# A change to a kernel

A Trainium2 kernel in raw Bass. Each change is traced through the code before it is run; then its result is given, and at the end why.

## The inputs

From the reference program:

~~~python
D_MODEL = 1024
BATCH = 1
SEQ = 256
DEPTH = 2
D_MIX = D_MODEL
CONV_W = D_MIX // 4
CONV_K = 31
POOL_W = D_MIX // 4
POOL_WINDOWS = (2, 4, 8, 16)
POOL_G = 4
POOL_GW = POOL_W // POOL_G
HEAD_DIM = 64
ATTN_W = D_MIX // 2
N_HEADS = ATTN_W // HEAD_DIM
IDX_HEADS = 4
IDX_DIM = 64
TOPK_MAX = 256
Q_BLOCK = 128
ROPE_THETA = 10000.0
PLE_DIM = 256
EPS = 1e-6
SPLITS = (CONV_W, CONV_W, CONV_W,
          POOL_W, POOL_W,
          ATTN_W, ATTN_W, ATTN_W, ATTN_W,
          IDX_HEADS * IDX_DIM, IDX_DIM, IDX_HEADS)
D_IN = 3 * CONV_W + 2 * POOL_W + 4 * ATTN_W + IDX_HEADS * IDX_DIM + IDX_DIM + IDX_HEADS
CTX_LEN = 256
GRID_W = 64
NEG_INF = -1e30
GLA_HEADS = 6
GLA_DK = 32
GLA_DV = 64
GLA_LOWRANK = 16
GLA_TAU = 16.0
GLA_CHUNK = 16
ROPE_BASE = 10000.0
SC_WIDTH = 256
SC_GROUPS = 4
NA_HEADS = 6
NA_DH = 64
NA_WIN_ROWS = 8
NA_WIN_COLS = 16
FFN_DIM = 2816
GLA_QK = GLA_HEADS * GLA_DK
GLA_V = GLA_HEADS * GLA_DV
NA_W = NA_HEADS * NA_DH
_drawn_inputs = setup_inputs
def setup_inputs(seed=0):
    out = dict(first_inputs(seed))
    for name, value in second_inputs(seed + 1).items():
        if name != "x":
            out[name + "_2"] = value
    return out
def setup_inputs(seed=0):
    import zlib
    import numpy as np
    out = dict(_drawn_inputs(seed))
    spreads = {}
    factors = {'conv_dw_b': 4.73,
     'conv_ln_b': 8.0,
     'conv_pw_b': 5.814,
     'pool_b': 6.271,
     'gla_wg2_fw_2': 2.916,
     'gla_bg_fw_2': 8.0,
     'gla_wg2_bw_2': 2.872,
     'gla_bg_bw_2': 8.0,
     'gla_norm_g_2': 6.386,
     'sc_conv_b_2': 8.0,
     'na_rpb_2': 64.0,
     'ffn_conv_b_2': 7.119,
     'norm_ffn_g_2': 2.962}
    for name, (base, spread) in spreads.items():
        noise = np.random.default_rng([zlib.crc32(name.encode()), seed]).standard_normal(out[name].shape)
        drawn = base * np.exp(spread * noise) if base else spread * noise
        out[name] = __import__('jax').numpy.asarray(drawn.astype(out[name].dtype))
    for name, factor in factors.items():
        out[name] = (out[name] * factor).astype(out[name].dtype)
    return out
~~~

## The kernel

This version passes the check below. Parts that the changes do not touch are left out, as marked.

~~~python
from contextlib import ExitStack
import numpy as np
import concourse.bass as bass
from concourse import mybir
F32 = mybir.dt.float32
F32R = mybir.dt.float32r
ALU = mybir.AluOpType
ACT = mybir.ActivationFunctionType
AX_X = mybir.AxisListType.X
P = 128
T = 256
TC = 512
TT = T // P
D = 1024
KS = D // P
DEPTH = 2
UNIT = 1024
# ... lines 18 to 28 left out
NATIVE_FROM = Z1["pin"]
# ... lines 30 to 32 left out
ROWS1 = (2, 5, 9, 12)
# ... lines 34 to 38 left out
GH, GDK, GDV = 6, 32, 64
# ... lines 40 to 42 left out
CH = 32
# ... lines 44 to 52 left out
def param_columns():
    cols, at = {}, 0
    def add(name, n):
        nonlocal at
        cols[name] = at
        at += n
# ... lines 59 to 63 left out
    for l in range(DEPTH):
        for name, n in (("nmix", KS), ("nffn", KS), ("bada", 48), ("glag", 1), ("scw", 6), ("scbias", 2),
                        ("fw", 3 * 2 * FT), ("fb", 2 * FT)):
            add(f"{name}{l}", n)
    add("fin2", KS)
    add("cvec", 2 * KS)
# ... lines 70 to 125 stand in the diff
def build(nc, ws, prm, cc, c1, c2, xt, ptin, mat1, wgp, nab, out):
    with ExitStack() as ctx:
        sems = {}
        def S(name):
            if name not in sems:
                sems[name] = ctx.enter_context(nc.semaphore(name))
            return sems[name]
        def sb(stack, name, shape, dt=F32):
            return stack.enter_context(nc.sbuf_tensor(name, shape, dt))
# ... lines 135 to 137 left out
        RAWB = sb(ctx, "RAWB", [P, RAW, UNIT])
        WHI = sb(ctx, "WHI", [P, SPL, UNIT], F32R)
        WLO = sb(ctx, "WLO", [P, SPL, UNIT], F32R)
        CST = sb(ctx, "CST", [P, NCC])
# ... lines 142 to 148 stand in the diff
            return CST[:, a:a + n]
        def prm_col(name, i=0, n=1):
            a = PC[name] + i
            return PRM[:, a:a + n]
# ... lines 153 to 218 left out
        bank = [ctx.enter_context(nc.psum_tensor(f"bank{i}", [P, 512], F32)) for i in range(8)]
# ... lines 220 to 227 left out
        def bl(ap, n):
            return ap.unsqueeze(2).broadcast_to([ap.shape[0], ap.shape[1], n])
# ... lines 230 to 259 left out
        def state(kind, j, h):
            if j == 2:
                at = 1536 + P * kind + GDV * (h - 4)
            else:
                at = (512 * j if kind < 2 else 1024 + T * j) + T * (kind % 2) + GDV * h
            return SZ[:, at:at + GDV]
# ... lines 266 to 272 stand in the diff
            def next_tile(self):
# ... lines 274 to 278 left out
        def ends_pair(it, uc=False):
# ... lines 280 to 283 left out
        def _(sp):
            for k in range(KS // 2):
# ... lines 286 to 297 stand in the diff
        @block.gpsimd
        def _(pool):
            me = Side(pool, "pool")
            pool.dma_start(CST[:], cc).then_inc(S("ld_cst"), 16)
            nc.gpsimd.memset(CV2[:], 0.0).then_inc(S("cv_zeroed"), 1)
# ... lines 303 to 351 left out
        def _(pe):
# ... lines 353 to 357 left out
            def unit():
                u = me.u
                me.u += 1
# ... lines 361 to 384 stand in the diff
                b = me.next_tile() if b is None else b
# ... lines 386 to 388 left out
                order = list(order or range(slabs))
                for i, s in enumerate(order):
# ... lines 391 to 399 left out
                    if i % 8 == 7 and i != slabs - 1:
                        ins.then_inc(S("unit_done"), 1)
                ins.then_inc(S("unit_done"), 1)
                read_by(b, freed)
# ... lines 404 to 410 stand in the diff
                    ins = nc.tensor.matmul(bank[b][:, 0:T], RAWB[:, u % RAW, s * P:(s + 1) * P], Y1[:, s, :],
                                           start=(s == 0), stop=(s == KS - 1))
                ins.then_inc(S("unit_done"), 1)
# ... lines 414 to 467 left out
                    ins = nc.tensor.matmul(bank[4][:, 0:n], cst("ones"), sq[:, s, 0:n], start=(s == 0), stop=(s == KS - 1))
# ... lines 469 to 477 left out
                    nc.tensor.matmul(bank[4][:, 0:n], cst("ones"), sq[:, k, 0:n], start=(k == 0), stop=False)
# ... lines 479 to 481 left out
                    ins = nc.tensor.matmul(bank[4][:, 0:n], cst("ones"), sq[:, last + k, 0:n], start=False, stop=(k == 1))
                ins.then_inc(S("ms_ready"), 1)
                read_by(4, "ms_eps")
            def attention(items, score, p, pt_bank, out, uc=False, between=None):
                n = len(items)
# ... lines 487 to 497 stand in the diff
# ... lines 498 to 508 left out
                                ins = nc.tensor.transpose(bank[b][:, c0 + k * P:c0 + (k + 1) * P], p[:, j % 3, e, k * P:(k + 1) * P], cst("ident"))
# ... lines 510 to 526 left out
            for l in range(DEPTH):
# ... lines 528 to 553 left out
                def index(i):
                    qt, h, b = i // IDXH, i % IDXH, 6 + i % 2
                    nk = P * (qt + 1)
                    if b in held:
                        pe.wait_ge(*held[b])
                    ins = nc.tensor.matmul(bank[b][:, 0:nk], Z[half(h), Z1["qi"] + h // 2, qt * P:(qt + 1) * P],
                                           Z[half(h), Z1["kiwi"], 0:nk], start=True, stop=True)
                    ins.then_inc(S("idx_ready"), 1)
                    read_by(b, "idx_freed")
# ... lines 563 to 638 left out
                        ins = nc.tensor.matmul(bank[b][:, 0:T], cst("ones256"), src[:, k, :], start=(k == 0), stop=(k == 1))
# ... lines 640 to 651 left out
                def ple():
                    hi, lo = unit()
                    for j in range(4):
# ... lines 655 to 662 left out
                        ins.then_inc(S("unit_done" if j == 3 else "ple_ready"), 1)
                        read_by(b, "ple_freed")
                for t in range(NZ1):
                    b = t % 4 if t < ATTEND_FROM - 1 else t % 2
                    if t < NATIVE_FROM:
# ... lines 668 to 678 stand in the diff
# ... lines 679 to 707 left out
            for l in range(DEPTH):
# ... lines 709 to 775 left out
                            ins = nc.tensor.transpose(bank[b][:, k * P:(k + 1) * P], KX[:, j, k * P:(k + 1) * P], cst("ident"))
# ... lines 777 to 809 left out
                def gated_tile(i):
                    pe.wait_ge(S("qd_ready"), me.nth("qd_ready"))
                    for j in range(3):
                        b = 4 if j == 2 else 2 * (i % 2) + j
                        if b in held:
                            pe.wait_ge(*held[b])
                        for c in range(NCH):
                            ins = nc.tensor.matmul(bank[b][key_rows(j, c), c * P:(c + 1) * P], keys(j, c, 2 * seqs)[:, i, :],
                                                   QD[:, i % 2, j, c * P:(c + 1) * P], start=True, stop=True)
                        ins.then_inc(S("a_ready"), 1)
                        read_by(b, "am_read")
# ... lines 821 to 863 left out
                            ins = nc.tensor.matmul(bank[4][:, 6 * i + 2 * k:6 * i + 2 * k + 2], OM[:, k, i * P:(i + 1) * P], cst("blk2"),
                                                   start=True, stop=True)
# ... lines 866 to 880 left out
                for i, name in enumerate(TILES2):
# ... lines 882 to 889 left out
                    if i == 15:
# ... lines 891 to 914 stand in the diff
                    if not uc:
# ... lines 916 to 923 left out
                def end_of_gated(i):
                    if i == 0:
# ... lines 926 to 931 stand in the diff
                    return nc.tensor.matmul(bk[:, 0:nk], ZB[half(e), Z2["nq"] + pr, o + qt * P:o + (qt + 1) * P],
                                            ZB[half(e), Z2["nk"] + pr, o:TC], start=True, stop=True)
                def pv2(j, it, bk):
                    pr, qt, nk, own = it
                    o, k0 = (T, 2) if own else (0, 0)
                    for kt in range(nk // P):
                        for e in range(2):
                            h = 2 * pr + e
                            ins = nc.tensor.matmul(bk[half(e), o + qt * P:o + (qt + 1) * P],
                                                   V2[:, k0 + kt, VW + h * 64:VW + (h + 1) * 64],
# ... lines 942 to 947 stand in the diff
                    stats_behind(m, n, SQ2)
                rows(5)
                fm_side_by_side(AHEAD, n, rhs, "up_freed", "x_split")
# ... lines 951 to 960 stand in the diff
        @block.scalar
        def _(act):
            me = Side(act, "act")
            split = 0
            def A(out, in_, func=ACT.Copy, **kw):
# ... lines 966 to 992 stand in the diff
                    for c in range(n // T):
# ... lines 994 to 1001 stand in the diff
                A(ROWS[:], bank[b][:]).then_inc(S("rows_copied"), 1)
# ... lines 1003 to 1028 left out
            def softmax(items, lbuf, ptbuf, stb, scale, done, together, between=None):
# ... lines 1030 to 1052 left out
                for j in (n - 2, n - 1):
                    act.wait_ge(S("pv_done"), me.nth("pv_done"))
                    done(items[j])
# ... lines 1056 to 1073 stand in the diff
                for t in range(TT):
# ... lines 1075 to 1098 left out
                def silu(name, g0, n):
                    z = Z1[name]
                    act.wait_ge(S("z_freed"), zb + z + n)
                    for k in range(0, n, 2):
# ... lines 1103 to 1114 stand in the diff
                    if t == 5:
# ... lines 1116 to 1123 stand in the diff
                    if t == 8:
# ... lines 1125 to 1194 left out
                for m in range(KS + 2):
# ... lines 1196 to 1201 left out
                    if m >= 3 and m % 2 == 1:
# ... lines 1203 to 1210 stand in the diff
            act.wait_ge(S("pw_freed"), 2 * DEPTH)
            me.seen["z_freed"] = NZ1 * DEPTH
            for l in range(DEPTH):
                uc = l < DEPTH - 1
                n = TC if uc else T
                seqs = 2 if uc else 1
                if l == 0:
                    act.wait_ge(S("ld_ctx"), 16)
# ... lines 1219 to 1227 stand in the diff
                    for t in range(4):
# ... lines 1229 to 1287 left out
                for i in range(NFIRST, NZ2):
# ... lines 1289 to 1310 left out
                    if i == 13:
                        act.wait_ge(S("z_freed"), me.nth("z_freed", 13))
                        A(ZB[:, Z2["r"]:Z2["r"] + 3, 0:n], ZB[:, Z2["r"]:Z2["r"] + 3, 0:n], ACT.Silu).then_inc(S("rsilu_ready"), 1)
                    if i == 14:
                        for j in range(3):
                            act.wait_ge(S("kt_ready"), me.nth("kt_ready"))
                            for a, b in ((0, TC),) if uc else ((0, P), (T, TC)):
# ... lines 1318 to 1326 stand in the diff
                def end_of_gated(i):
# ... lines 1328 to 1341 left out
                        A(NHI[:, 5 + k, 0:n], OY[:, k, 0:n]).then_inc(S("xh_ready"), 1)
# ... lines 1343 to 1368 stand in the diff
                    if p >= 2:
# ... lines 1370 to 1375 left out
        def _(dve):
            me = Side(dve, "dve")
            V = nc.vector
# ... lines 1379 to 1404 stand in the diff
                    V.scalar_tensor_tensor(t, m, -0.5, g, ALU.mult, ALU.mult).then_inc(S("dve_chain"), 1)
# ... lines 1406 to 1408 left out
                    V.scalar_tensor_tensor(o, t, 1.5, g, ALU.add, ALU.mult).then_inc(S(last), 1)
                    dve.wait_ge(S(last), me.nth(last))
            def add_squares(m, n, sq):
# ... lines 1412 to 1417 left out
                V.tensor_tensor(sq[:, 0:2, 0:n], sq[:, 0:2, 0:n], sq[:, at:at + 2, 0:n], ALU.add).then_inc(S("sq_used"), 1)
# ... lines 1419 to 1421 left out
            def stats(n, ms):
                dve.wait_ge(S("ms_ready"), me.nth("ms_ready"))
                V.tensor_scalar(ms[:, 0, 0:n], bank[4][:, 0:n], EPS, None, ALU.add).then_inc(S("ms_eps"), 1)
                rsqrt(ms[:, 0, 0:n], ms[:, 2, 0:n], ms[:, 1, 0:n], ms[:, 3, 0:n])
            def split_lo(n, src, o, done, slabs=range(KS)):
# ... lines 1427 to 1438 stand in the diff
                for i in range(n + 1):
                    if i < n:
                        k, nk = i % 3, items[i][2]
                        if i >= 3:
# ... lines 1443 to 1449 stand in the diff
                        V.tensor_scalar(stb[:, k, 1, :], stb[:, k, 0, :], -scale, None, ALU.mult).then_inc(S("l_ready"), 1)
# ... lines 1451 to 1463 left out
# ... lines 1464 to 1479 stand in the diff
                rest(4)
# ... lines 1481 to 1494 left out
                def index(i):
                    qt, h = i // IDXH, i % IDXH
                    nk = P * (qt + 1)
                    dve.wait_ge(S("idx_freed"), me.nth("idx_freed"))
                    if h == 0:
                        ins = V.tensor_scalar(SC[:, qt, 0:nk], RL[:, i % 2, 0:nk], WI[:, qt, h:h + 1], None, ALU.mult)
                    else:
                        ins = V.scalar_tensor_tensor(SC[:, qt, 0:nk], RL[:, i % 2, 0:nk], WI[:, qt, h:h + 1],
                                                     SC[:, qt, 0:nk], ALU.mult, ALU.add)
                    ins.then_inc(S("rl_used"), 1)
                    dve.wait_ge(S("rl_used"), me.nth("rl_used"))
# ... lines 1506 to 1535 left out
                def attend(k):
# ... lines 1537 to 1558 left out
# ... lines 1559 to 1565 stand in the diff
# ... lines 1566 to 1572 left out
# ... lines 1573 to 1580 stand in the diff
# ... lines 1581 to 1641 left out
                for m in range(KS):
# ... lines 1643 to 1647 left out
                    V.tensor_tensor(X[:, m, 0:T], X[:, m, 0:T], PL[:, m, :], ALU.add).then_inc(S("x_new"), 1)
            stats(T, MS1)
# ... lines 1650 to 1661 stand in the diff
# ... lines 1662 to 1673 left out
            def residual(l, n, gate, units, sq):
                for m in range(KS):
                    rest(units)
                    add_squares(m, n, sq)
                    dve.wait_ge(S("unit_done"), me.u)
# ... lines 1679 to 1686 left out
            dve.wait_ge(S("x_new"), me.nth("x_new", KS * (DEPTH + 1)))
            for l in range(DEPTH):
                uc = l < DEPTH - 1
# ... lines 1690 to 1696 stand in the diff
# ... lines 1697 to 1700 left out
                def rope(t):
# ... lines 1702 to 1707 left out
                    V.tensor_tensor(z, z, AM[:, 0:T], ALU.add).then_inc(S("rope_done"), 1)
# ... lines 1709 to 1797 left out
                def masks(i):
                    def across(ap, n):
                        return ap.rearrange("p (c h t) -> p c h t", c=NCH, h=n)
                    def mask(name, n):
                        return c2v(name).rearrange("p (c t) -> p c t", c=NCH).unsqueeze(2).broadcast_to([P, NCH, n, CH])
                    four, two = AF[:, i, 0:512], AF[:, i, 512:768]
                    b = 2 * (i % 2)
                    dve.wait_ge(S("a_ready"), me.nth("a_ready"))
                    V.tensor_tensor(across(four, 4), across(bank[b][:], 4), mask("maskf", 4), ALU.mult).then_inc(S("am_read"), 1)
                    dve.wait_ge(S("a_ready"), me.nth("a_ready"))
                    V.tensor_tensor(across(AM[:], 4), across(bank[b + 1][:], 4), mask("maskb", 4), ALU.mult).then_inc(S("am_read"), 1)
                    dve.wait_ge(S("a_ready"), me.nth("a_ready"))
                    last = across(bank[4][:], 4)
                    V.tensor_tensor(across(two, 2), last[:, :, 0:2, :], mask("maskf", 2), ALU.mult)
                    V.tensor_tensor(across(OM[:, 2, 0:T], 2), last[:, :, 2:4, :], mask("maskb", 2), ALU.mult).then_inc(S("am_read"), 1)
                    dve.wait_ge(S("am_read"), me.nth("am_read", 3))
                    V.tensor_tensor(four, four, AM[:], ALU.add)
                    V.tensor_tensor(two, two, OM[:, 2, 0:T], ALU.add).then_inc(S("af_ready"), 1)
                    dve.wait_ge(S("af_ready"), me.nth("af_ready"))
# ... lines 1817 to 1868 left out
# ... lines 1869 to 1888 stand in the diff
# ... lines 1889 to 1912 left out
                softmax(items2(uc), bias2, L2, ST2, 1.0, False, end_of_gated)
                for k in range(3):
# ... lines 1915 to 1934 stand in the diff
                            j = w * FT + p
                            V.scalar_tensor_tensor(y[:, :, 1:], b[:, :, :-1], prm_col(f"fw{l}", j),
                                                   y[:, :, 1:], ALU.mult, ALU.add).then_inc(S("dve_chain"), 1)
                            dve.wait_ge(S("dve_chain"), me.nth("dve_chain"))
                            V.scalar_tensor_tensor(y[:, :, :-1], b[:, :, 1:], prm_col(f"fw{l}", 4 * FT + j),
                                                   y[:, :, :-1], ALU.mult, ALU.add).then_inc(S("up_freed"), 1)
# ... lines 1941 to 1963 left out
def tm_units(w):
    t = w.reshape(KS, P, -1).transpose(1, 0, 2)
    return [t[:, s:s + 2].reshape(P, -1) for s in range(0, KS, 2)]
# ... lines 1967 to 1980 left out
    q, k, v, lf, lb, r, sb_, sc_, sx, nq, nk, nv = o[:12]
# ... lines 1982 to 1996 left out
def constants():
    f = np.float32
    cc, c1, c2 = np.zeros((P, NCC), f), np.zeros((P, NC1), f), np.zeros((P, NC2), f)
    def put(arr, table, name, value):
        a, n = table[name]
        arr[:, a:a + n] = value
    i = np.arange(P)
    put(cc, CC, "ident", np.eye(P))
    put(cc, CC, "ones", 1.0 / D)
# ... lines 2006 to 2012 stand in the diff
            perm[d + 32, d] = -1.0
# ... lines 2014 to 2054 left out
def kernel(**inp):
# ... lines 2056 to 2059 left out
    ws = np.zeros((NU, P, UNIT), f)
    at = 0
    def put(units):
# ... lines 2063 to 2123 stand in the diff
        prm[:, PC[name]:PC[name] + vec.shape[1]] = vec
    for l in range(DEPTH):
# ... lines 2126 to 2155 left out
    cc, c1, c2 = constants()
# ... lines 2157 to 2164 left out
~~~

## The check

Each version is built for the chip and then run in the instruction-level simulator with its race detector on. The run must end, and the outputs must be finite and agree with the reference within bounds. A version can fail by a data race, a semaphore race, a deadlock, NaN or inf, wrong values, a read of memory that it has not written, or a refusal by the build. The simulator fills memory that was never written with NaN and refuses most reads of bytes that still belong to an earlier tile.

## Change 1, to the kernel above

~~~diff
--- before.py
+++ after.py
@@ -70,56 +70,63 @@
     return cols, at
 PC, NPC = param_columns()
 ROW_U = 4
-GATED_ROWS = ((5, 6, 7), (5, 6))
-UP_ROWS = 9
+ROW_TILES = 12
+BESIDE_ROWS = (5, 4)
+UP_GROUPS = (1, 4, 2)
+UP_ROWS = sum(UP_GROUPS)
+RAW, SPL, AHEAD = 4, 3, 2
 def up_half(l, m):
     return l == 0 and m % 2 == 0 and 4 <= m < 4 + 4 * UP_ROWS
-ROW_TILES = 12
-def unit_widths():
-    w, plain = [], []
-    def add(widths):
-        w.extend(widths)
-        plain.extend([False] * len(widths))
-    def rows(n):
-        w.extend([UNIT] * (n * ROW_U))
-        plain.extend([True] * (n * ROW_U))
-    def half_rows():
-        w.extend([UNIT] * 2)
-        plain.extend([True] * 2)
+def up_group(m):
+    tile = (m - 4) // 4
+    for b, n in enumerate(UP_GROUPS):
+        if tile < n:
+            return 5 + b, tile, n
+        tile -= n
+def up_end(m):
+    return m % 4 == 2 and up_half(0, m) and up_group(m)[1] == up_group(m)[2] - 1
+def stream():
+    widths, native, rows_at = [], [], []
+    def add(ws, unsplit=False):
+        widths.extend(ws)
+        native.extend([unsplit] * len(ws))
+    def rows(units):
+        rows_at.extend([len(widths) + AHEAD] * units)
     for l in range(DEPTH):
-        rows(1 if l > 0 else 0)
+        rows(ROW_U if l > 0 else 0)
         add([UNIT] * 4)
         for t in range(NZ1):
-            w.append(UNIT)
-            plain.append(t >= NATIVE_FROM)
-            if t in ROWS1:
-                half_rows()
+            add([UNIT], t >= NATIVE_FROM)
+            rows(2 if l == 0 and t in ROWS1 else 0)
         add([UNIT] * (1 + KS + 1 + KS))
-    rows(1)
+    rows(ROW_U)
     for l in range(DEPTH):
-        rows(1)
+        rows(ROW_U)
         add([2 * VW] * 4 + [UNIT] * NFIRST + [2 * VW] * 4 + [UNIT] * (NZ2 - NFIRST))
-        rows(len(GATED_ROWS[l]))
+        rows(BESIDE_ROWS[l] * ROW_U)
         add([UNIT] * KS)
-        rows(1)
+        rows(ROW_U)
         for m in range(2 * FT):
             add([UNIT])
-            if up_half(l, m):
-                half_rows()
+            rows(2 if up_half(l, m) else 0)
         add([UNIT, UNIT, 6 * P] * KS)
-    return w, plain
-WIDTHS, PLAIN = unit_widths()
-NU = len(WIDTHS)
-SPLIT_UNITS = [u for u in range(NU) if not PLAIN[u]]
-SPLIT_NO = [sum(not p for p in PLAIN[:u]) for u in range(NU)]
-RAW, SPL, AHEAD = 4, 3, 2
+    order = []
+    for w in range(len(widths)):
+        order.extend([-1] * rows_at.count(w) + [w])
+    return widths, native, order
+WIDTHS, NATIVE, ORDER = stream()
+NW, NU = len(WIDTHS), len(ORDER)
+W_AT = [ORDER.index(w) for w in range(NW)]
+R_AT = [u for u in range(NU) if ORDER[u] < 0]
+SPLIT_W = [w for w in range(NW) if not NATIVE[w]]
+SPLIT_NO = [sum(not x for x in NATIVE[:w]) for w in range(NW)]
 def layout(names):
     out, at = {}, 0
     for name, n in names:
         out[name] = (at, n)
         at += n
     return out, at
-CC, NCC = layout([("ident", P), ("ones", P), ("ones256", P), ("blk", P), ("glrone", 1), ("sel", 2), ("qsc", 1), ("blk2", 2)])
+CC, NCC = layout([("ident", P), ("ones", P), ("ones256", P), ("blk", P), ("glrone", 1), ("sel", 10), ("qsc", 1), ("blk2", 2)])
 C1, NC1 = layout([("perm", P), ("cos", T), ("sin", T), ("causal", 2 * T), ("win0", 4 * T), ("win1", 4 * P)])
 C2, NC2 = layout([("perm", P), ("cos", T), ("sin", T), ("uf", T), ("ub", T), ("maskf", P), ("maskb", P),
                   ("bd4", T), ("bd2", P)])
@@ -142,7 +149,7 @@
         PRM = sb(ctx, "PRM", [P, NPC])
         MOD = sb(ctx, "MOD", [P, DEPTH, 48, 2])
         GM = sb(ctx, "GM", [P, KS, 2])
-        CV2 = sb(ctx, "CV2", [P, KS, 32])
+        CV2 = sb(ctx, "CV2", [P, KS, 40])
         ROWS = sb(ctx, "ROWS", [P, 512])
         def cst(name):
             a, n = CC[name]
@@ -266,7 +273,7 @@
         GATE_BANK, O_BANK = (7, 4, 5, 6), (6, 7, 5)
         class Side:
             def __init__(self, eng, name):
-                self.eng, self.name, self.seen, self.u, self.tile = eng, name, {}, 0, 0
+                self.eng, self.name, self.seen, self.u, self.r, self.tile = eng, name, {}, 0, 0, 0
             def nth(self, name, k=1):
                 self.seen[name] = self.seen.get(name, 0) + k
                 return self.seen[name]
@@ -286,12 +293,15 @@
                 sp.dma_start(X[:, 2 * k:2 * k + 2, 0:T], xt[:, 2 * k:2 * k + 2, 0:T]).then_inc(S(f"ld_x{k}"), 16)
             for u in range(NU):
                 if u >= RAW:
-                    if PLAIN[u - RAW]:
-                        sp.wait_ge(S("unit_done"), u - RAW + 1)
+                    w = ORDER[u - RAW]
+                    if w < 0:
+                        sp.wait_ge(S("row_done"), R_AT.index(u - RAW) + 1)
+                    elif NATIVE[w]:
+                        sp.wait_ge(S("unit_done"), w + 1)
                     else:
-                        sp.wait_ge(S("lo_ready"), SPLIT_NO[u - RAW] + 1)
-                w = WIDTHS[u]
-                sp.dma_start(RAWB[:, u % RAW, 0:w], ws[u, :, 0:w]).then_inc(S(f"raw{u % RAW}"), 16)
+                        sp.wait_ge(S("lo_ready"), SPLIT_NO[w] + 1)
+                n = UNIT if ORDER[u] < 0 else WIDTHS[ORDER[u]]
+                sp.dma_start(RAWB[:, u % RAW, 0:n], ws[u, :, 0:n]).then_inc(S(f"raw{u % RAW}"), 16)
             sp.wait_ge(S("x_new"), KS * (DEPTH + 2))
             sp.dma_start(out, X[:, :, 0:T]).then_inc(S("stored"), 16)
             sp.wait_ge(S("stored"), 16)
@@ -361,24 +371,25 @@
                 k = SPLIT_NO[u]
                 pe.wait_ge(S("lo_ready"), k + 1)
                 return WHI[:, k % SPL, :], WLO[:, k % SPL, :]
-            def rows(b, s0=0, s1=KS):
-                if s0 == 0 and b in held:
+            def rows(b, s0=0, s1=KS, at=0, tiles=1):
+                if s0 == 0 and at == 0 and b in held:
                     pe.wait_ge(*held[b])
                 for s in range(s0, s1):
-                    u = me.u
+                    u = R_AT[me.r]
                     if s % 2 == 0:
                         pe.wait_ge(S(f"raw{u % RAW}"), 16 * (u // RAW + 1))
                     g = 32 * (s % 4)
-                    ins = nc.tensor.matmul(bank[b][g:g + 32, :], CV2[:, s, :], RAWB[:, u % RAW, (s % 2) * 512:(s % 2 + 1) * 512],
-                                           start=(s < 4), stop=(s >= 4))
+                    ins = nc.tensor.matmul(bank[b][g:g + 32, :], CV2[:, s, 8 - 2 * at:40 - 2 * at],
+                                           RAWB[:, u % RAW, (s % 2) * 512:(s % 2 + 1) * 512],
+                                           start=(s < 4 and at == 0), stop=(s >= 4 and at == tiles - 1))
                     if s % 2 == 1:
-                        ins.then_inc(S("unit_done"), 1)
-                        me.u += 1
-            def columns(b):
+                        ins.then_inc(S("row_done"), 1)
+                        me.r += 1
+            def columns(b, tiles=1):
                 pe.wait_ge(S("rows_copied"), me.nth("rows_copied"))
                 for j in range(4):
-                    ins = nc.tensor.matmul(bank[b][:, 2 * j:2 * j + 2], ROWS[:, j * P:(j + 1) * P], cst("sel"),
-                                           start=True, stop=True)
+                    ins = nc.tensor.matmul(bank[b][:, 2 * tiles * j:2 * tiles * (j + 1)], ROWS[:, j * P:(j + 1) * P],
+                                           cst("sel")[:, 0:2 * tiles], start=True, stop=True)
                 ins.then_inc(S("cols_ready"), 1)
                 read_by(b, "mod_done")
             def fm(slabs, n, rhs, freed, given=None, given_from=0, order=None, b=None):
@@ -404,7 +415,7 @@
             def native(b, freed):
                 if b in held:
                     pe.wait_ge(*held[b])
-                u = me.u
+                u = W_AT[me.u]
                 me.u += 1
                 pe.wait_ge(S(f"raw{u % RAW}"), 16 * (u // RAW + 1))
                 for s in range(KS):
@@ -487,11 +498,11 @@
                 for i in range(n + 3):
                     if i < n:
                         for e in range(2):
-                            b = 2 * (i % 2) + e
+                            b = (2 * i + e) % 3
                             if b in held:
                                 pe.wait_ge(*held[b])
                         for e in range(2):
-                            b = 2 * (i % 2) + e
+                            b = (2 * i + e) % 3
                             ins = score(items[i], e, bank[b])
                             read_by(b, "s_freed")
                         ins.then_inc(S("s_ready"), 1)
@@ -668,11 +679,11 @@
                         fm(KS, T, x_lat, "z_freed", b=b)
                     else:
                         native(b, "z_freed")
-                    if t in ROWS1:
-                        i = ROWS1.index(t) % 2
-                        rows(5, 4 * i, 4 * i + 4)
-                    if t in (7, 14):
-                        columns(5)
+                    if l == 0 and t in ROWS1:
+                        i = ROWS1.index(t)
+                        rows(5, 4 * (i % 2), 4 * (i % 2) + 4, i // 2, 2)
+                    if l == 0 and t == 14:
+                        columns(5, 2)
                     if t == 5:
                         pe.wait_ge(S("ld_c1"), 16)
                         head_weights()
@@ -891,24 +902,8 @@
                         states()
                 pe.wait_ge(S("z_freed"), me.nth("z_freed", NZ2 - NFIRST))
                 pe.wait_ge(S("ek_ready"), me.nth("ek_ready"))
-                if uc:
-                    gated_tile(0)
-                    rows(5)
-                    gated_tile(1)
-                    columns(5)
-                    rows(6)
-                    gated_tile(2)
-                    columns(6)
-                    rows(7)
-                    gated_tile(3)
-                    columns(7)
-                else:
-                    gated_tile(0)
-                    rows(5)
-                    gated_tile(1)
-                    columns(5)
-                    rows(6)
-                    columns(6)
+                for i in range(2 * seqs):
+                    gated_tile(i)
                 pe.wait_ge(S("af_ready"), me.nth("af_ready", 2))
                 for pr in range(3):
                     ins = gated_latent(pr)
@@ -926,6 +921,8 @@
                         output_means()
                     if i == 1:
                         output_scales()
+                    if i >= 1 and i - 1 < 2 * BESIDE_ROWS[l]:
+                        rows(3, 4 * ((i - 1) % 2), 4 * ((i - 1) % 2) + 4, (i - 1) // 2, BESIDE_ROWS[l])
                 def score2(it, e, bk):
                     pr, qt, nk, own = it
                     o = T if own else 0
@@ -942,6 +939,7 @@
                                                    PT2[:, j % 2, e, kt * P:(kt + 1) * P], start=(kt == 0), stop=(kt == nk // P - 1))
                     return ins
                 attention(items2(uc), score2, L2, lambda e: (4 + e, 0), pv2, uc, end_of_gated)
+                columns(3, BESIDE_ROWS[l])
                 pe.wait_ge(S("y_split"), me.nth("y_split", 5))
                 for m in range(KS):
                     fm(KS, n, rhs, "wo_freed", "y_split" if m == 0 else None, 5)
@@ -951,10 +949,11 @@
                 columns(5)
                 for m in range(AHEAD, 2 * FT):
                     fm(KS, n, rhs, "up_freed")
+                    if uc and up_end(m - 2):
+                        columns(up_group(m - 2)[0], up_group(m - 2)[2])
                     if up_half(l, m):
-                        rows(5, 2 * (m % 4), 2 * (m % 4) + 4)
-                    if m % 4 == 3 and up_half(l, m - 1):
-                        columns(5)
+                        b, at, tiles = up_group(m)
+                        rows(b, 2 * (m % 4), 2 * (m % 4) + 4, at, tiles)
                 for m in range(KS):
                     fm(FT, n, lambda s: (HHI[:, s, 0:n], HLO[:, s, 0:n]), "wo_freed", "hid_split" if m == 0 else None)
                     stats_behind(m, n, SQF)
@@ -966,27 +965,22 @@
                 return nc.scalar.activation(out, in_, func, **kw)
             def split_to(n):
                 nonlocal split
-                while split < min(n, NU):
-                    u, k = split, SPLIT_NO[split]
+                while split < min(n, NW):
+                    u, k, w = W_AT[split], SPLIT_NO[split], WIDTHS[split]
                     split += 1
-                    if PLAIN[u]:
+                    if NATIVE[split - 1]:
                         continue
                     act.wait_ge(S(f"raw{u % RAW}"), 16 * (u // RAW + 1))
                     if k >= SPL:
-                        act.wait_ge(S("unit_done"), SPLIT_UNITS[k - SPL] + 1)
-                    w = WIDTHS[u]
+                        act.wait_ge(S("unit_done"), SPLIT_W[k - SPL] + 1)
                     A(WHI[:, k % SPL, 0:w], RAWB[:, u % RAW, 0:w]).then_inc(S("hi_ready"), 1)
-            def rest(n=1, rows=0):
+            def rest(n=1):
                 for _ in range(n):
-                    me.u += 1 + rows
+                    me.u += 1
                     split_to(me.u + AHEAD)
-            def plain(n):
-                me.u += n
-            def ahead():
-                split_to(me.u + AHEAD)
-            def unit(n=1, rows=0):
-                rest(n, rows)
-                act.wait_ge(S("unit_done"), me.u - rows)
+            def unit(n=1):
+                rest(n)
+                act.wait_ge(S("unit_done"), me.u)
             def shift_hi(l, n, shift):
                 for s in range(KS):
                     act.wait_ge(S("t_ready"), me.nth("t_ready"))
@@ -994,8 +988,9 @@
                         w = slice(c * T, (c + 1) * T)
                         ins = A(NHI[:, s, w], TB2[:, s, w], ACT.Identity, bias=MOD[:, l, shift + s, c:c + 1])
                     ins.then_inc(S("xh_ready"), 1)
-            def copy_rows(b, u):
-                act.wait_ge(S("unit_done"), u)
+            def copy_rows(b, tiles=1):
+                me.r += tiles * ROW_U
+                act.wait_ge(S("row_done"), me.r)
                 if made_rows[0] > 0:
                     act.wait_ge(S("cols_ready"), me.nth("cols_ready"))
                 made_rows[0] += 1
@@ -1056,18 +1051,16 @@
             act.dma_start(PRM[:], prm).then_inc(S("ld_prm"), 16)
             act.wait_ge(S("ld_prm"), 16)
             act.wait_ge(S("cv_zeroed"), 1)
-            A(CV2[:, :, 0:2], prm_col("cvec", 0, 2 * KS).rearrange("p (s c) -> p s c", c=2), ACT.Silu).then_inc(S("c_ready"), 1)
+            A(CV2[:, :, 8:10], prm_col("cvec", 0, 2 * KS).rearrange("p (s c) -> p s c", c=2), ACT.Silu).then_inc(S("c_ready"), 1)
             for l in range(DEPTH):
                 if l == 0:
                     for k in range(KS // 2):
                         act.wait_ge(S(f"ld_x{k}"), 16)
                         squares(T, Y1, 2 * k, 2 * k)
-                    ahead()
+                    split_to(AHEAD)
                 guess(MS1[:, 0, :], MS1[:, 2, :], "ms_eps")
                 if l > 0:
-                    plain(ROW_U)
-                    copy_rows(5, me.u)
-                    ahead()
+                    copy_rows(5)
                 zb = NZ1 * l
                 split_hi(T, Y1, 0, "t_ready")
                 unit(4)
@@ -1103,12 +1096,9 @@
                         ins = A(GT1[:, g0 + k:g0 + k + 2, :], Z[:, z + k:z + k + 2, :], ACT.Silu)
                     ins.then_inc(S("silu_ready"), 1)
                 for t in range(NZ1):
-                    half_rows = 2 if t in ROWS1 else 0
-                    unit(1, half_rows)
+                    unit()
                     A(Z[:, t, :], bank[t % 4 if t < ATTEND_FROM - 1 else t % 2][:, 0:T], ACT.Identity,
                       bias=prm_col(f"bin{l}", t)).then_inc(S("z_freed"), 1)
-                    if t in ROWS1[1::2]:
-                        rows_u = me.u
                     if t == 3:
                         act.wait_ge(S("z_freed"), zb + 4)
                         A(SG[:], Z[:, Z1["glu"]:Z1["glu"] + 2, :], ACT.Sigmoid).then_inc(S("glu_ready"), 1)
@@ -1116,8 +1106,8 @@
                         for qt in range(TT):
                             act.wait_ge(S("wi_ready"), me.nth("wi_ready"))
                             A(WI[:, qt, :], bank[6 + qt][:, 64:64 + IDXH]).then_inc(S("wi_freed"), 1)
-                    if t in (6, 13):
-                        copy_rows(5, rows_u)
+                    if l == 0 and t == 13:
+                        copy_rows(5, 2)
                     if t == 7:
                         act.wait_ge(S("ki_roped"), l + 1)
                         A(Z[64:P, Z1["kiwi"], :], Z[0:64, Z1["kiwi"], :]).then_inc(S("ki_ready"), 1)
@@ -1203,8 +1193,7 @@
                         squares(T, Y1, m - 3, m - 3)
                 summed[0] += 1
             guess(MS1[:, 0, :], MS1[:, 2, :], "ms_eps")
-            plain(ROW_U)
-            copy_rows(5, me.u)
+            copy_rows(5)
             act.wait_ge(S("x_new"), me.nth("x_new", KS))
             act.wait_ge(S("x_split"), me.nth("x_split", KS * DEPTH))
             act.wait_ge(S("y_split"), me.nth("y_split", KS * DEPTH))
@@ -1219,9 +1208,7 @@
                 if l == 0:
                     stats(TC, SQ2)
                 guess(MS2[:, 0, :], MS2[:, 2, :], "ms_eps")
-                plain(ROW_U)
-                copy_rows(7, me.u)
-                ahead()
+                copy_rows(7)
                 shift_hi(l, TC, SH1)
                 act.wait_ge(S("x_split"), me.nth("x_split", KS))
                 def values(v):
@@ -1318,9 +1305,6 @@
                                 ins = A(OM[:, j, a:b], bank[4 + j][:, a:b])
                             ins.then_inc(S("kt_copied"), 1)
                 act.wait_ge(S("z_freed"), me.nth("z_freed", NZ2 - 13))
-                for b in GATED_ROWS[l]:
-                    plain(ROW_U)
-                    copy_rows(b, me.u)
                 for k in range(3):
                     act.wait_ge(S("gpv_done"), me.nth("gpv_done"))
                     A(OM[:, k, 0:n], bank[O_BANK[k]][:, 0:n], ACT.Square).then_inc(S("osq_ready"), 1)
@@ -1343,26 +1327,24 @@
                 if l == 0:
                     act.wait_ge(S("o_freed"), me.nth("o_freed", 2 * DEPTH))
                 softmax(items2(uc), L2, PT2, ST2, 1.0, done2, False, end_of_gated)
-                ahead()
+                copy_rows(3, BESIDE_ROWS[l])
                 act.wait_ge(S("y_split"), me.nth("y_split", KS))
                 residual(n, 1, SQ2)
                 guess(MS2[:, 0, 0:n], MS2[:, 2, 0:n], "ms_eps")
-                plain(ROW_U)
-                copy_rows(5, me.u)
-                ahead()
+                copy_rows(5)
                 shift_hi(l, n, SH2)
                 act.wait_ge(S("x_split"), me.nth("x_split", KS))
                 for p in range(FT + 2):
                     if p < FT:
                         for w in range(2):
-                            unit(1, 2 if up_half(l, 2 * p + w) else 0)
+                            unit()
                             j = w * FT + p
                             if w == 0 and p >= 3:
                                 act.wait_ge(S("hid_split"), me.nth("hid_split"))
                             A(CF[:, w, p % 3, 0:n], bank[me.next_tile()][:, 0:n], ACT.Identity,
                               bias=prm_col(f"fb{l}", j), scale=prm_col(f"fw{l}", 2 * FT + j)).then_inc(S("centre_ready"), 1)
-                        if p % 2 == 1 and up_half(l, 2 * p):
-                            copy_rows(5, me.u - 1)
+                        if uc and up_end(2 * p):
+                            copy_rows(up_group(2 * p)[0], up_group(2 * p)[2])
                     if 1 <= p < FT + 1:
                         act.wait_ge(S("up_freed"), me.nth("up_freed", 2))
                         A(CF[:, 0, (p - 1) % 3, 0:n], CF[:, 0, (p - 1) % 3, 0:n], ACT.Silu).then_inc(S("fsilu_ready"), 1)
@@ -1379,26 +1361,21 @@
             split = 0
             def split_to(n):
                 nonlocal split
-                while split < min(n, NU):
-                    u, k = split, SPLIT_NO[split]
+                while split < min(n, NW):
+                    u, k, w = W_AT[split], SPLIT_NO[split], WIDTHS[split]
                     split += 1
-                    if PLAIN[u]:
+                    if NATIVE[split - 1]:
                         continue
                     dve.wait_ge(S("hi_ready"), k + 1)
-                    w = WIDTHS[u]
                     V.tensor_tensor(WLO[:, k % SPL, 0:w], RAWB[:, u % RAW, 0:w], WHI[:, k % SPL, 0:w].bitcast(F32),
                                     ALU.subtract).then_inc(S("lo_ready"), 1)
-            def rest(n=1, rows=0):
+            def rest(n=1):
                 for _ in range(n):
-                    me.u += 1 + rows
+                    me.u += 1
                     split_to(me.u + AHEAD)
-            def plain(n):
-                me.u += n
-            def ahead():
-                split_to(me.u + AHEAD)
-            def unit(n=1, rows=0):
-                rest(n, rows)
-                dve.wait_ge(S("unit_done"), me.u - rows)
+            def unit(n=1):
+                rest(n)
+                dve.wait_ge(S("unit_done"), me.u)
             def rsqrt(m, g, t, out, done="dve_chain"):
                 dve.wait_ge(S("rs_guess"), me.nth("rs_guess"))
                 for o, last in ((g, "dve_chain"), (out, done)):
@@ -1427,12 +1404,15 @@
                 for s in slabs:
                     dve.wait_ge(S("xh_ready"), me.nth("xh_ready"))
                     V.tensor_tensor(NLO[:, s, o:o + n], src[:, s, 0:n], NHI[:, s, o:o + n].bitcast(F32), ALU.subtract).then_inc(S(done), 1)
-            def modulation(b):
+            def modulation(b, tiles=1):
                 l, first = taken[0] // ROW_TILES, 4 * (taken[0] % ROW_TILES)
-                taken[0] += 1
+                taken[0] += tiles
                 dve.wait_ge(S("cols_ready"), me.nth("cols_ready"))
-                V.tensor_tensor(MOD[:, l, first:first + 4, :], bank[b][:, 0:8].rearrange("p (j c) -> p j c", c=2),
-                                bl(prm_col(f"bada{l}", first, 4), 2), ALU.add).then_inc(S("mod_done"), 1)
+                for i in range(tiles):
+                    at = slice(first + 4 * i, first + 4 * i + 4)
+                    made = bank[b][:, 0:8 * tiles].rearrange("p (j r c) -> p j r c", j=4, c=2)[:, :, i, :]
+                    ins = V.tensor_tensor(MOD[:, l, at, :], made, bl(prm_col(f"bada{l}", at.start, 4), 2), ALU.add)
+                ins.then_inc(S("mod_done"), 1)
             taken = [0]
             def softmax(items, bias, lbuf, stb, scale, together, between=None):
                 n = len(items)
@@ -1443,7 +1423,7 @@
                             dve.wait_ge(S("pt_ready"), me.nth("pt_ready", 1 if together else 2))
                         dve.wait_ge(S("s_ready"), me.nth("s_ready"))
                         for e in range(2):
-                            V.tensor_tensor_reduce(out=lbuf[:, k, e, 0:nk], in0=bank[2 * (i % 2) + e][:, 0:nk], in1=bias(items[i], e),
+                            V.tensor_tensor_reduce(out=lbuf[:, k, e, 0:nk], in0=bank[(2 * i + e) % 3][:, 0:nk], in1=bias(items[i], e),
                                                    scale=1.0, scalar=-3.0e38, op0=ALU.add, op1=ALU.max,
                                                    accum_out=stb[:, k, 0, e:e + 1]).then_inc(S("s_freed"), 1)
                         dve.wait_ge(S("s_freed"), me.nth("s_freed", 2))
@@ -1464,16 +1444,13 @@
             dve.wait_ge(S("dve_chain"), me.nth("dve_chain"))
             for l in range(DEPTH):
                 if l == 0:
-                    ahead()
+                    split_to(AHEAD)
                     me.nth("sq_ready", KS // 2)
                 stats(T, MS1)
                 for s in range(KS):
                     V.scalar_tensor_tensor(Y1[:, s, :], X[:, s, 0:T], prm_col(f"norm{l}", s), MS1[:, 3, :],
                                            ALU.mult, ALU.mult).then_inc(S("t_ready"), 1)
                 zb = NZ1 * l
-                if l > 0:
-                    plain(ROW_U)
-                    ahead()
                 split_lo(T, Y1, 0, "x_split")
                 if l > 0:
                     modulation(5)
@@ -1559,7 +1536,7 @@
                     if k in TAPS_AFTER:
                         taps(*TAPS_AFTER[k])
                 for t in range(NZ1):
-                    rest(1, 2 if t in ROWS1 else 0)
+                    rest()
                     if t == 4:
                         dve.wait_ge(S("glu_ready"), l + 1)
                         dve.wait_ge(S("z_freed"), zb + 2)
@@ -1573,8 +1550,8 @@
                     if t == 8:
                         dve.wait_ge(S("z_freed"), zb + Z1["qi"] + 2)
                         rope(1, "qi_roped")
-                    if t in (8, 15):
-                        modulation(5)
+                    if l == 0 and t == 15:
+                        modulation(5, 2)
                     if t == 10:
                         dve.wait_ge(S("wi_freed"), TT * (l + 1))
                         dve.wait_ge(S("ple_hi"), l + 1)
@@ -1650,12 +1627,10 @@
             for s in range(KS):
                 V.scalar_tensor_tensor(X[:, s, 0:T], X[:, s, 0:T], prm_col("fin1", s), MS1[:, 3, :],
                                        ALU.mult, ALU.mult).then_inc(S("x_new"), 1)
-            plain(ROW_U)
             def modulate(l, n, gain, shift, scale):
                 V.scalar_tensor_tensor(GM[:], MOD[:, l, scale:scale + KS, :], 1.0, bl(prm_col(gain, 0, KS), 2),
                                        ALU.add, ALU.mult).then_inc(S("dve_chain"), 1)
                 dve.wait_ge(S("dve_chain"), me.nth("dve_chain"))
-                ahead()
                 for s in range(KS + 1):
                     for c in range(n // T):
                         w = slice(c * T, (c + 1) * T)
@@ -1690,7 +1665,6 @@
                 n = TC if uc else T
                 seqs = 2 if uc else 1
                 nt = 2 * seqs
-                plain(ROW_U)
                 if uc:
                     modulation(5)
                     me.nth("sq_ready", KS // 2)
@@ -1869,20 +1843,8 @@
                 me.tile += NZ2
                 dve.wait_ge(S("z_freed"), me.nth("z_freed", NZ2 - 10))
                 dve.wait_ge(S("rsilu_ready"), me.nth("rsilu_ready"))
-                plain(len(GATED_ROWS[l]) * ROW_U)
-                if uc:
-                    masks(0)
-                    masks(1)
-                    modulation(5)
-                    masks(2)
-                    modulation(6)
-                    masks(3)
-                    modulation(7)
-                else:
-                    masks(0)
-                    masks(1)
-                    modulation(5)
-                    modulation(6)
+                for i in range(nt):
+                    masks(i)
                 for k in range(3):
                     output(k)
                 def end_of_gated(i):
@@ -1915,20 +1877,19 @@
                     dve.wait_ge(S("xh_ready"), me.nth("xh_ready"))
                     V.tensor_tensor(NLO[:, 5 + k, 0:n], OY[:, k, 0:n], NHI[:, 5 + k, 0:n].bitcast(F32),
                                     ALU.subtract).then_inc(S("y_split"), 1)
-                ahead()
+                modulation(3, BESIDE_ROWS[l])
                 residual(l, n, G1, 1, SQ2)
                 dve.wait_ge(S("wo_freed"), me.nth("wo_freed", KS))
                 stats(n, MS2)
-                plain(ROW_U)
                 modulate(l, n, f"nffn{l}", SH2, SC2)
                 for p in range(FT + 2):
                     if p == 2:
                         modulation(5)
-                    if p % 2 == 0 and up_half(l, 2 * p - 2):
-                        modulation(5)
+                    if uc and up_end(2 * p - 4):
+                        modulation(up_group(2 * p - 4)[0], up_group(2 * p - 4)[2])
                     if p < FT:
                         for w in range(2):
-                            unit(1, 2 if up_half(l, 2 * p + w) else 0)
+                            unit()
                             dve.wait_ge(S("centre_ready"), me.nth("centre_ready"))
                             b = seq(bank[me.next_tile()][:, 0:n], n)
                             y = seq(CF[:, w, p % 3, 0:n], n)
@@ -2006,7 +1967,7 @@
     put(cc, CC, "ones256", 1.0 / CONV_W)
     put(cc, CC, "blk", (i[:, None] // 64 == i[None, :] // 64) / 64.0)
     put(cc, CC, "glrone", ((i == 16) | (i == 48))[:, None])
-    put(cc, CC, "sel", i[:, None] % 32 == np.arange(2)[None, :])
+    put(cc, CC, "sel", i[:, None] % 32 == np.arange(10)[None, :])
     perm = np.zeros((P, P))
     for d in range(P):
         if d % 64 < 32:
@@ -2063,61 +2024,41 @@
         nonlocal at
         for u in units:
             assert u.shape[1] == WIDTHS[at]
-            ws[at, :, 0:u.shape[1]] = u
+            ws[W_AT[at], :, 0:u.shape[1]] = u
             at += 1
     def tiles(w, n=None):
         for m in range((w.shape[1] if n is None else n) // P):
             put(fm_units(w, m * P + np.arange(P)))
-    taken = 0
-    def rows(n):
-        nonlocal taken
-        for _ in range(n):
-            l, c = taken // ROW_TILES, taken % ROW_TILES * 512
-            put(tm_units(a["w_ada_2"][l][:, c:c + 512]))
-            taken += 1
-    halves = []
-    def half_rows():
-        nonlocal taken
-        if not halves:
-            l, c = taken // ROW_TILES, taken % ROW_TILES * 512
-            halves.extend(tm_units(a["w_ada_2"][l][:, c:c + 512]))
-            taken += 1
-        put([halves.pop(0), halves.pop(0)])
+    for i in range(DEPTH * ROW_TILES):
+        l, c = i // ROW_TILES, i % ROW_TILES * 512
+        for k, u in enumerate(tm_units(a["w_ada_2"][l][:, c:c + 512])):
+            ws[R_AT[i * ROW_U + k]] = u
     cols, v = columns1()
     v1 = v
     for l in range(DEPTH):
         w = a["w_in"][l]
-        rows(1 if l > 0 else 0)
         put(tm_units(w[:, v:v + 512]))
         for t, c in enumerate(cols):
             put(fm_units(w, c))
-            if t in ROWS1:
-                half_rows()
         pw = a["ple_w"][l].reshape(2, P, KS, P).transpose(1, 2, 0, 3)
         put([pw[:, 0:4].reshape(P, -1)])
         tiles(a["w_out"][l])
         put([pw[:, 4:8].reshape(P, -1)])
         tiles(a["ple_gate_w"][l])
-    rows(1)
     cols2, v, nv = columns2()
     for l in range(DEPTH):
         w = a["w_in_2"][l]
-        rows(1)
         put(tm_units(w[:, v:v + VW]))
         for c in cols2[:NFIRST]:
             put(fm_units(w, c))
         put(tm_units(w[:, nv:nv + VW]))
         for c in cols2[NFIRST:]:
             put(fm_units(w, c))
-        rows(len(GATED_ROWS[l]))
         tiles(a["w_out_2"][l])
-        rows(1)
         for m in range(2 * FT):
             put(fm_units(a["ffn_w_up_2"][l], m % 2 * FFN + m // 2 * P + np.arange(P)))
-            if up_half(l, m):
-                half_rows()
         tiles(a["ffn_w_down_2"][l])
-    assert at == NU
+    assert at == NW and len(R_AT) == DEPTH * ROW_TILES * ROW_U
     prm = np.zeros((P, NPC), f)
     def par(name, vec):
         vec = vec.reshape(-1, P).T
~~~

### Trace

1. Hunks in order.
- Stream tables: `unit_widths` becomes `stream()`; `ORDER`, `W_AT`, `R_AT`, `SPLIT_W`; `BESIDE_ROWS`, `UP_GROUPS`; "sel" grows to 10 columns.
- `CV2` 32 to 40 columns; `Side.r` added.
- SP: slot release through `row_done`, `unit_done` or `lo_ready`.
- PE: `rows`/`columns` take `at`, `tiles`; `native` uses `W_AT`; score banks become `(2*i+e)%3`; rows move to bank 5 (layer 0 only), bank 3 (beside attention) and banks 5, 6, 7 (up).
- ACT: `split_to`, `rest`, `unit`, `copy_rows`; `CV2` written at 8:10; copies moved.
- DVE: the same helpers, `modulation(b, tiles)`, softmax banks; masks run without modulations.
- Host: "sel" values and row units placed at `R_AT`.

2. Row-tile count. Stream: first half 4 x 2 units = 2 tiles, layer 1 gives 1, after the loop 1; second half layer 0: 1 + 5 + 1 + 7; layer 1: 1 + 4 + 1. Total 24 = DEPTH * ROW_TILES, so `len(R_AT)` = 96 and the assertion holds. Do grouped modulations cross a layer? Tiles taken are 0-1, 2, 3, 4, 5-9, 10, 11, 12-15, 16-17, 18, 19-22, 23. None crosses 12.

3. Packing arithmetic. The window `CV2[:, s, 8-2*at:40-2*at]` is 32 wide; `at`=0 takes 8:40, `at`=4 takes 0:32. The vector at 8:10 lands in window columns 2at, 2at+1; the rest is zero from the gpsimd memset, which ACT awaits by `cv_zeroed`. Tile `at` therefore adds only to rows 2at, 2at+1 of each 32-row group and zeros elsewhere. `columns` gives column 2*tiles*j + 2*at + c, using sel[p, q] = (p%32==q), at most 10 columns. `modulation` views 8*tiles columns as (j r c) and takes r=i: shape [128, 4, 2], matching `MOD[:, l, at, :]` and the broadcast bias. The layouts agree.

4. Accumulate flags. `start=(s < 4 and at == 0)`: s=0..3 start one quadrant each. The Trainium skill on PSUM says a first matmul clears the bits of its bank and quadrants only, so the four starts do not harm each other. Later tiles have start False on set bits and add. All 32 rows and 512 columns are written before ACT copies 128 x 512. No unwritten read.

5. Slot ring, rows of four or more. `rows_at` is `len(widths)+AHEAD`, so the order is len, len+1, rows, len+2. Could row unit 2, which reuses the slot of `len`, wait for a unit consumed after it? `len` and `len+1` there are split units (V, wo, up), freed by `lo_ready`. ACT and DVE run `split_to(me.u + AHEAD)` in the last `rest` of the preceding stretch, reaching len+1; the WHI slot for it needs `unit_done` of len-2, already past. Unit len+2 is awaited only by the next `rest`, which stands after `copy_rows` (`copy_rows(3, ...)` precedes `residual`). No cycle.

6. Slot ring, halves. Up: m+1, m+2, r, r, m+3, m+4, r, r. The row at u needs u-4, the previous pair, consumed after fm(m-2). Unit m+3 needs `lo_ready` of m+1. In the first half the order is t-1, t, t+1, t+2, r0, r1: r0 needs t-1, r1 needs t, both consumed before `rows`. Closed by `fm`/`native` preceding `rows` on PE.

7. SP counts. `row_done` rises on odd s, one per two slabs, which is one unit; SP waits `R_AT.index(u - RAW) + 1`. `unit_done` now counts weight units only, and SP, ACT (`SPLIT_W[k - SPL] + 1`) and `unit` use the same numbering. Each has PE as its only incrementer, so a threshold is met by one increment.

8. Three score banks. i=0: 0, 1; i=1: 2, 0; i=2: 1, 2; i=3: 0, 1. At i=1 bank 0 awaits item 0's first `s_freed`; at i=2 bank 2 awaits item 1's first. `read_by` runs in e order, as DVE increments. DVE uses the same formula. Does tighter reuse lock? DVE on item i-1 awaits `pt_ready` three items back, whose score was issued well before; the transpose lines are partly left out, but the `n + 3` loop gives trailing stages of at most three trips. No cycle shows.

9. Rows beside attention, bank 3. Scores leave it, PT uses 4 and 5, and previously nothing but scores could hold 3. The first trip waits `held[3]`. Are there enough trips? Layer 0 needs i=1..10, layer 1 needs i=1..8. The PE loop runs `range(n + 3)`; an item is a head pair and a query tile, so layer 1 has 3 x 2 = 6 items, i=0..8, just enough if `between` is called on every trip. The calling line and `items2` are left out. Layer 0 with both sequences has about 12 items, ample.

10. After attention: PE `columns(3, ...)` waits `rows_copied`; ACT `copy_rows(3, ...)` waits `row_done`; DVE `modulation(3, ...)` waits `cols_ready`. PE's next fm into bank 3 waits `mod_done`. The chain is acyclic. `ROWS` reuse is covered by `cols_ready` of the previous copy, one per copy.

11. DVE read of fresh MOD. The Trainium skill on VectorE says consecutive operations without a semaphore may read stale data. Layer 0's modulation writes columns 20-39; `residual` with G1 reads column 16+m if gates are third, and columns 16-19 are older (tile 4). Column 20 comes at m=4. If `next_tile` cycles four banks, one of the first four fm calls took bank 3 after `mod_done`, and DVE awaits later `unit_done`. `next_tile` and the residual body are left out; `modulate` stands behind `ms_ready` waits. No unordered read can be shown.

12. Up groups. Ends: m=6 (bank 5), 22 (bank 6), 30 (bank 7). ACT copies at p=3, 11, 15; PE runs `columns` after fm(8), fm(24), fm(32), before the next group's rows; DVE takes them at p=5, 13, 17. For p=3, ACT has split unit 9 already, so fm(8) can proceed. p=1 gives m=-2, rejected by `4 <= m`. Rows of m=4 wait bank 5's `mod_done`, issued by DVE at p=2 before it handles unit 4. Tiles 10, 11 finish layer 0's last gate before the down pass.

13. First-half bank 5: accumulation now spans t=2..12, copied at t=13, columns at 14, taken at 15. The old pause between t=7 and t=9 could only matter if another user took bank 5 there; lines 679-707 are left out and no printed line does so.

14. Removed waits in the gated part: only the row copies and modulations of banks 5-7 go; `masks` keeps `a_ready`, `am_read`, `af_ready`, and PE keeps `am_read` holds. AM is rewritten only after the `af_ready` wait.

15. Space: CV2 grows 8 x 8 x 4 = 256 B and CST 32 B per partition; the total cannot be formed.

16. Weighing. Counts, packing, ring order and chains all close on printed lines. The riskiest new access is the split accumulation in bank 3 with eight halves in nine trips of layer 1; `for i in range(n + 3)` closes it so far as printed. The forecast is a pass, with remaining doubt in hidden lines.

Verdict before the run: it passes the check (chance of passing: 77 in 100).

### Result

The version passed the check. It also gave the right result on a Trainium2 chip.

## Why change 1 passed

A near version failed with a data race:

~~~text
PsumBankConflict: PSUM bank conflict (core 0): PE WRITE(bank5) and the earlier Activation READ(bank5) both use PSUM bank 5, partitions 0-31, and nothing orders them: the earlier instruction is Activation instruction #602 and engine PE is only synchronized with Activation instructions through #598.
Prior Instruction I-11260 : ACT Activation wait:S[cols_ready]>=6 out=[dt.float32@ROWS_set:[[512, 128], [1, 512]]] in=[dt.float32@bank5_set:[[512, 128], [1, 512]], 0, 1, 0] func=ActivationFunctionType.Copy  update:S[rows_copied]++1
[cut]
~~~

From that version to this one:

~~~diff
--- before.py
+++ after.py
@@ -80,8 +80,10 @@
 def up_group(m):
     tile = (m - 4) // 4
-    for n in UP_GROUPS:
+    for b, n in enumerate(UP_GROUPS):
         if tile < n:
-            return tile, n
+            return 5 + b, tile, n
         tile -= n
+def up_end(m):
+    return m % 4 == 2 and up_half(0, m) and up_group(m)[1] == up_group(m)[2] - 1
 def stream():
     widths, native, rows_at = [], [], []
@@ -948,8 +950,9 @@
                 for m in range(AHEAD, 2 * FT):
                     fm(KS, n, rhs, "up_freed")
+                    if uc and up_end(m - 2):
+                        columns(up_group(m - 2)[0], up_group(m - 2)[2])
                     if up_half(l, m):
-                        rows(5, 2 * (m % 4), 2 * (m % 4) + 4, *up_group(m))
-                    if m % 4 == 0 and up_half(l, m - 2) and up_group(m - 2)[0] == up_group(m - 2)[1] - 1:
-                        columns(5, up_group(m - 2)[1])
+                        b, at, tiles = up_group(m)
+                        rows(b, 2 * (m % 4), 2 * (m % 4) + 4, at, tiles)
                 for m in range(KS):
                     fm(FT, n, lambda s: (HHI[:, s, 0:n], HLO[:, s, 0:n]), "wo_freed", "hid_split" if m == 0 else None)
@@ -1341,6 +1344,6 @@
                             A(CF[:, w, p % 3, 0:n], bank[me.next_tile()][:, 0:n], ACT.Identity,
                               bias=prm_col(f"fb{l}", j), scale=prm_col(f"fw{l}", 2 * FT + j)).then_inc(S("centre_ready"), 1)
-                        if p % 2 == 1 and up_half(l, 2 * p) and up_group(2 * p)[0] == up_group(2 * p)[1] - 1:
-                            copy_rows(5, up_group(2 * p)[1])
+                        if uc and up_end(2 * p):
+                            copy_rows(up_group(2 * p)[0], up_group(2 * p)[2])
                     if 1 <= p < FT + 1:
                         act.wait_ge(S("up_freed"), me.nth("up_freed", 2))
@@ -1883,6 +1886,6 @@
                     if p == 2:
                         modulation(5)
-                    if p % 2 == 1 and up_half(l, 2 * p - 4) and up_group(2 * p - 4)[0] == up_group(2 * p - 4)[1] - 1:
-                        modulation(5, up_group(2 * p - 4)[1])
+                    if uc and up_end(2 * p - 4):
+                        modulation(up_group(2 * p - 4)[0], up_group(2 * p - 4)[2])
                     if p < FT:
                         for w in range(2):
~~~

The easiest place to break is the boundary between row groups in the up pass. At m=8 PE starts a new group with `start=(s < 4 and at == 0)`; without a wait before it, ACT may still be copying the group that ended at m=6.

The near version issued `rows(5, ...)` at m=8 before `columns(5, ...)`. `columns` holds the only printed `rows_copied` wait, and `held[5]` still named the earlier `mod_done`. The message fits: the ACT copy of bank5 waits `cols_ready` >= 6. Each copy after the first waits for one more, which makes it the seventh, the one-tile group copied at p=3. The PE instruction is cut off; partitions 0-31 match s=0, so it is likely the first `rows` matmul of m=8. The rule, no unordered accesses by two engines to one PSUM bank and quadrant, comes from the message and the Trainium skill's PSUM page.

Now `if uc and up_end(m - 2):` runs `columns` first, so PE waits `rows_copied`. `return 5 + b, tile, n` also puts the next group in bank 6. Reordering alone in bank 5 would hang (not run): `rows` would wait for `mod_done`, which DVE issues at p=5, after unit m=9 that PE has not reached.

The trace in hindsight. The forecast was right. Step 12 decided it: it placed `columns` "before the next group's rows" with ends 6, 22 and 30, which recount correctly. It listed banks 5, 6 and 7 without saying why neighbouring groups differ.

Step 9 is false in "previously nothing but scores could hold 3". In `gated_tile`, odd i with j=1 gives `2 * (i % 2) + j` = 3, held by `am_read`. The `held` wait in `rows` covers that too.

Step 6 gives one order for the whole first half, but with `ROWS1 = (2, 5, 9, 12)` it holds only at t=2 and t=9. At t=5 and t=12 three weight units stand between two row pairs, so r0 needs the second unit of the previous pair and r1 needs t. The first up pair, at m=4, has no previous pair and needs units 3 and 4. PE consumes all of these before those `rows`, so the conclusion of the step stands.

Step 16 named bank 3 as riskiest; the near run failed in bank 5. Steps 8, 9, 11 and 13 leaned on left-out lines (transposes, `items2`, `next_tile`, lines 679-707). The pass settles that the trips sufficed and no race, hang or refusal arose; the chip result was right too.

To carry over. When a PSUM bank gathers several groups in turn, check that the wait on the copy-out comes before the next group's first matmul. Then check that any bank-free wait there does not depend on a reader that itself waits for later work of the same engine.
